# A change to a kernel

A Trainium2 kernel in raw Bass. Each change is traced through the code before it is run; then its result is given, and at the end why.

## The inputs

From the reference program:

~~~python
D_MODEL = 1024
BATCH = 1
SEQ = 512
DEPTH = 1
CTX_LEN = 256
GRID_W = 64
D_MIX = D_MODEL
D_ATTN = D_MIX // 2
D_CONV = D_MIX - D_ATTN
HEAD_DIM = 64
N_Q_HEADS = D_ATTN // HEAD_DIM
N_KV_HEADS = 2
GROUP = N_Q_HEADS // N_KV_HEADS
ROPE_AXIS_DIM = HEAD_DIM // 2
ROPE_THETA = 10000.0
Q_BLOCK = 128
CONV_WIDTH = 31
CONV_PAD = (CONV_WIDTH - 1) // 2
EPS = 1e-6
Q_LO, Q_HI = 0, D_ATTN
K_LO, K_HI = Q_HI, Q_HI + N_KV_HEADS * HEAD_DIM
V_LO, V_HI = K_HI, K_HI + N_KV_HEADS * HEAD_DIM
ZA_LO, ZA_HI = V_HI, V_HI + D_ATTN
GLU_LO, GLU_HI = ZA_HI, ZA_HI + 2 * D_CONV
ZC_LO, ZC_HI = GLU_HI, GLU_HI + D_CONV
D_IN = ZC_HI
N_MIXERS = 2
MIX_WIDTH = 3 * D_MODEL // 4
MEM_WIDTH = D_MODEL - MIX_WIDTH
MEM_HEADS = 4
MEM_HEAD_DIM = MEM_WIDTH // MEM_HEADS
MEM_TOKENS = 256
RWKV_HEADS = MIX_WIDTH // HEAD_DIM
DECAY_LORA = 64
ICLR_LORA = 64
GATE_LORA = 128
RWKV_COLS = 3 * MIX_WIDTH + DECAY_LORA + ICLR_LORA + GATE_LORA
RWKV_IN = RWKV_COLS + MEM_WIDTH
D_FF = 4 * D_MODEL
def setup_inputs(seed=0):
    out = dict(first_inputs(seed))
    for name, value in second_inputs(seed + 1).items():
        if name != "x":
            out[name + "_2"] = value
    return out
def setup_inputs(seed=0):
    import zlib
    import numpy as np
    out = dict(_drawn_inputs(seed))
    spreads = {}
    factors = {'ctx': 3.117,
     'b_mod': 2.964,
     'q_norm_w': 8.0,
     'k_norm_w': 8.0,
     'conv_b': 7.034,
     'conv_ln_w': 3.613,
     'conv_ln_b': 8.0,
     'b_pw': 5.864,
     'mem_norm_g_2': 8.0,
     'mem_q_norm_g_2': 8.0,
     'mem_k_norm_g_2': 8.0,
     'rw_w2_2': 4.837,
     'rw_a0_2': 3.578,
     'rw_k_k_2': 11.239,
     'rw_lnx_g_2': 11.696,
     'rw_lnx_b_2': 55.264,
     'norm_ffn_g_2': 3.637,
     'rw_r_k_2': 3.107}
    for name, (base, spread) in spreads.items():
        noise = np.random.default_rng([zlib.crc32(name.encode()), seed]).standard_normal(out[name].shape)
        drawn = base * np.exp(spread * noise) if base else spread * noise
        out[name] = jnp.asarray(drawn.astype(out[name].dtype))
    for name, factor in factors.items():
        out[name] = (out[name] * factor).astype(out[name].dtype)
    return out
~~~

## The kernel

This version passes the check below. Parts that the changes do not touch are left out, as marked.

~~~python
from contextlib import ExitStack
import numpy as np
import concourse.bass as bass
from concourse import mybir
F32 = mybir.dt.float32
F32R = mybir.dt.float32r
ALU = mybir.AluOpType
ACT = mybir.ActivationFunctionType
AX = mybir.AxisListType.X
P = 128
D = 1024
DK = D // P
S = 512
SC = 256
SM = 256
DH = 64
NQ = 4
CK = 4
TAPS = 31
PAD = (TAPS - 1) // 2
SKEYS = SC + S
KT = SKEYS // P
MT = SM // P
NP = 6
C = 64
NC = S // C
G = 4
NG = NC // G
LEVELS = (2, 4, 8, 16, 32)
FF = 4096 // P
HALVES = 2
FH_TILES = FF // HALVES
DOWN_BLOCKS = FH_TILES // DK
GRID_W = 64
EPS = 1e-6
GN_EPS = 64e-5
DECAY = float(np.exp(-0.5))
KK_LEAST = 1e-24
KK_SCALE = 2.0 ** 16
SIG_MOST = 1e18
RING = 6
SBUF_AT, SBUF_WORDS = 4128, 57344
UNITS = NQ * 2 * (S // P)
MUNITS = 2 * 2 * (S // P)
# ... lines 45 to 50 stand in the diff
VEC = [("norm_w", 8), ("b_shift", 8), ("b_scale", 8), ("b_gate", 8), ("qn", 1), ("kn", 1),
       ("conv_b", 4), ("ln_w", 4), ("ln_b", 4), ("b_pw", 4), ("conv_w", 4 * TAPS), ("mu", 20),
       ("w0", 6), ("a0", 6), ("k_k", 6), ("k_a", 6), ("r_k", 6), ("lnx_g", 6), ("lnx_b", 6),
       ("g_mix", 8), ("g_ffn", 8), ("g_mem", 8), ("mqn", 1), ("mkn", 1), ("cc", 16)]
AT = {}
_n = 0
for _k, _w in VEC:
    AT[_k] = _n
    _n += _w
NVEC = _n
LORA_AT, G2_AT = NVEC, NVEC + 768
NSMALL = NVEC + 2 * 768
MU_WDAD, MU_GD, MU_PAIR = 0, 1, 2
TAB = [("cos", S), ("sin", S), ("reset", S), ("rot", P), ("heads", P), ("ones", P), ("ident", P),
       ("before", P), ("upto", P), ("m1", P)] + [(f"m{b}", P) for b in LEVELS]
TAT = {}
_n = 0
for _k, _w in TAB:
    TAT[_k] = (_n, _w)
    _n += _w
NTAB = _n
BLOCKS = (["kmem0", "kmem1"]
          + [f"shift{k}" for k in range(DK)] + [f"scale{k}" for k in range(DK)] + ["vmem0", "vmem1"]
          + [f"{x}{i}" for i in range(CK) for x in "ag"]
          + ["k", "v"] + [f"q{j}" for j in range(NQ)] + [f"zc{i}" for i in range(CK)]
          + [f"za{j}" for j in range(NQ)] + [f"gate{k}" for k in range(DK)] + ["pw0", "pw1"]
          + [f"out{m}" for m in range(DK)]
          + ["wdad", "gd"] + [f"{x}_{p}" for p in range(NP) for x in "krv"] + ["qm0", "qm1"]
          + [f"mix{m}" for m in range(DK)]
          + [n for h in range(HALVES)
             for n in ([f"up{m}" for m in range(h * FH_TILES, (h + 1) * FH_TILES)]
                       + [f"down{h}_{m}_{b}" for m in range(DK) for b in range(DOWN_BLOCKS)])])
BLOCK_AT = {n: i for i, n in enumerate(BLOCKS)}
IN_BLOCKS = BLOCKS[BLOCK_AT["a0"]:BLOCK_AT["gate0"]]
SPLIT = IN_BLOCKS + [n for n in BLOCKS if n.startswith(("out", "mix", "up", "down"))]
SPLIT_AT = {n: i for i, n in enumerate(SPLIT)}
OUT_ORDER = (4, 5, 6, 7, 0, 1, 2, 3)
CAT_ORDER = (0, 1, 2, 3, 4, 6, 7, 5)
BESIDE_CHAIN = [[("k", 0, 2)], [("k", 2, 4)], [("k", 4, 6)], [("k", 6, DK)], [("r", 0, 1)], [("r", 1, 4)],
                [("r", 4, DK)]]
assert len(BESIDE_CHAIN) == NC - 1 and MU_CHAIN + NC - 1 + 3 == MUNITS + MAHEAD + 1
def beside_chain(p, x):
    return f"{x}_{p + 2}" if p + 2 < NP else {"k": "qm0", "r": "qm1"}[x]
def beside_level(p, b):
    last = {LEVELS[0]: ["gm"], LEVELS[1]: ["gv"], LEVELS[3]: ["gg"]}.get(b, []) if p else []
    following = {LEVELS[1]: ["v"], LEVELS[3]: ["bon"]}.get(b, []) if p + 1 < NP else []
    return [f"{x}_{p - 1}" for x in last] + [f"{x}_{p + 1}" for x in following]
QZ_BLOCKS = [f"q{j}" for j in range(NQ)] + [f"zc{i}" for i in range(CK)] + [f"za{j}" for j in range(NQ)]
def psum_order():
    o = [(n, 1, None) for n in ("mem_sum", "ctx_sum", "kmem0", "kmem1", "hs0", "hs1")]
    rotation = [None]
    def add(*names):
# ... lines 103 to 107 left out
    for n, x in enumerate(QZ_BLOCKS):
# ... lines 109 to 111 left out
        elif n <= NQ:
# ... lines 113 to 115 left out
    for i in range(UNITS + AHEAD + 1):
        if i < UNITS:
            o.append((f"s{i}", 2, pair % 3 * 2))
            pair += 1
        if 0 <= i - AHEAD < UNITS:
            o.append((f"pt{i - AHEAD}", 2, pair % 3 * 2))
# ... lines 122 to 124 left out
        v = i - AHEAD - 1
# ... lines 126 to 137 left out
    for p in range(NP):
# ... lines 139 to 166 left out
        elif not final:
# ... lines 168 to 176 left out
def psum_plan():
    last, count, at, plan = [None] * 8, [0] * 8, 0, {}
    for name, n, pinned in psum_order():
        here = at % 8 if pinned is None else at % 8 % 7 if pinned == ROTATE_7 else pinned
        count[here] += 1
        before = []
        for b in range(here, here + n):
            if last[b] is not None and last[b] not in before:
                before.append(last[b])
            last[b] = name
        assert name not in plan, name
        plan[name] = (here, n, count[here], before)
        at = here + n
    return plan
def last_product(block):
    for g in ("shift", "scale", "gate"):
# ... lines 193 to 196 left out
def build(nc, small, tables, xT, ctxT, memT, weights, outT):
    plan = psum_plan()
    with ExitStack() as ctx:
        room = [SBUF_AT]
        placed = {}
        def sb(name, *shape):
            words = int(np.prod(shape[1:]))
            placed[name] = room[0]
            t = nc.alloc_sbuf_tensor_at(name, list(shape), F32, offset=4 * room[0])
# ... lines 206 to 208 left out
        def over(name, base, at, *shape):
            return nc.alloc_sbuf_tensor_at(name, list(shape), F32R, offset=4 * (placed[base] + at))
        def sem(name):
            return ctx.enter_context(nc.semaphore(name))
# ... lines 213 to 229 left out
        SMALLT = sb("small_temps", P, 256)
# ... lines 231 to 246 left out
        PR = region(8 * S, AHEAD + 1, SKEYS)
        PT = region(8 * S + (AHEAD + 1) * SKEYS, 2, SKEYS)
# ... lines 249 to 273 left out
        MPR = region(inputs + 4 * S, MAHEAD + 1, SM)
        MPT = region(inputs + 6 * S, 2, SM)
        CATH = over("mixed_high", "work", 0, P, DK, S)
        CATL = over("mixed_low", "work", half, P, DK, S)
        SQ2 = region(inputs, DK, S)
        WH = [over("in_weights_high", "work", 0, P, 2, D)]
        WL = [over("in_weights_low", "work", DK * S, P, 2, D)]
        WH.append(over("out_weights_high", "work", 0, P, 2, D))
        WL.append(over("out_weights_low", "work", 16 * S, P, 2, D))
        WH.append(over("weights_high", "work", 2 * FH_TILES * S, P, 2, D))
        WL.append(over("weights_low", "work", 2 * FH_TILES * S + 2 * D, P, 2, D))
        OUTH = over("gated_high", "normed", 0, P, DK, S)
        OUTL = over("gated_low", "work", DK * S, P, DK, S)
        SQ1 = QZ.rearrange("p a b c -> p (a b) c")
        FS = region(0, FH_TILES, S)
        FL = over("hidden_low", "work", 0, P, FH_TILES, S)
        FH = over("hidden_high", "work", FH_TILES * S, P, FH_TILES, S)
        UH = over("normed_high", "mixed", 0, P, DK, S)
        UL = over("normed_low", "normed", 0, P, DK, S)
        assert half + DK * S <= 2 * FH_TILES * S and 2 * FH_TILES * S + 4 * D <= WORKW
        def col(name, i=0, rows=slice(0, P)):
            return SV[rows, AT[name] + i:AT[name] + i + 1]
        def cols(name, i, n):
            return SV[:, AT[name] + i:AT[name] + i + n]
        def tab(name):
            return TB[:, TAT[name][0]:TAT[name][0] + TAT[name][1]]
        def tab4(name):
            return tab(name)[:, None, :].to_broadcast([P, G, P])
        NEG = SMALLT[:, 0:12]
        KA1 = SMALLT[:, 12:18]
        MU1 = SMALLT[:, 18:38]
        SILU_C = SMALLT[:, 38:54].rearrange("p (k w) -> p k w", k=DK)
        SILU_E = SMALLT[:, 54:70]
        ROWMAX, NEGMAX, ROWSUM, ROWINV = (SMALLT[:, 72 + 4 * i:76 + 4 * i] for i in range(4))
        ELC = [SMALLT[:, 96 + i * NC:96 + (i + 1) * NC] for i in range(2)]
        full = [sem(f"psum_full{b}") for b in range(8)]
        free = [sem(f"psum_free{b}") for b in range(8)]
        slot = [sem(f"slot_loaded{i}") for i in range(RING)]
        tables_in, small_in, mem_in, x_in, ctx_in = map(
            sem, ("tables_in", "small_in", "mem_in", "x_in", "ctx_in"))
        token_tables_in = sem("token_tables_in")
        mod_block_used = sem("mod_block_used")
        squares, rstd, normed = sem("squares_ready"), sem("rstd_ready"), sem("normed_ready")
        res_squares = sem("residual_squares_ready")
        c_exp, c_den, c_sig, c_ready = map(sem, ("c_exp", "c_den", "c_sigmoid", "c_silu_ready"))
        mod_ready = sem("modulation_ready")
        consts_ready = sem("derived_columns_ready")
        sig_exp, sig_den, sig_out = map(sem, ("sigmoid_exp", "sigmoid_denominator", "sigmoid_ready"))
        head_sq, head_rs = sem("head_squares_ready"), sem("head_rstd_ready")
        q_ready, k_ready = sem("q_ready"), sem("k_ready")
        zeroed = sem("zeroed")
        negmax, probs_scaled, pt_used = sem("negmax_ready"), sem("probs_scaled"), sem("row_sums")
        conv_out, conv_sq, conv_rs, conv_ln, conv_act = map(
            sem, ("conv_out", "conv_squares", "conv_rstd", "conv_normed", "conv_act"))
        partial = sem("shift_partial")
        inverse_ready = sem("inverse_sums_ready")
        low_used = sem("tanh_placed")
        scan_done, exps_done = sem("log_decays_ready"), sem("decays_ready")
        kk_sq, kk_rs, bonus_in = sem("kk_squares"), sem("kk_rstd"), sem("bonus_in")
        bd_ready, v_ready = sem("a_b_blocks_ready"), sem("v_blocks_ready")
        k_blocks, r_ready, key_step, gn_done = map(sem, ("k_blocks_ready", "r_blocks_ready", "key_step", "gn_done"))
        x_first = sem("inverse_started")
        gn_sq, gn_rs = sem("gn_squares"), sem("gn_rstd")
        w_high, w_low, half_used = map(sem, ("weights_high_ready", "weights_low_ready", "first_down_block_used"))
        cat_high, cat_low = sem("mixed_high_ready"), sem("mixed_low_ready")
        out_high, out_low = sem("gated_high_ready"), sem("gated_low_ready")
        u_high, u_low = sem("normed_high_ready"), sem("normed_low_ready")
        h_relu, h_high, h_low = map(sem, ("hidden_relu", "hidden_high_ready", "hidden_low_ready"))
        out_stored = sem("out_stored")
        act_step, vec_step = sem("act_step"), sem("vec_step")
        def bank(name, w=None, rows=slice(0, P)):
            b, n, _, _ = plan[name]
            return psum[rows, b * S:b * S + (w or n * S)]
        def bank4(name):
            return bank(name).rearrange("p (g t) -> p g t", g=G)
        def is_full(name):
            return full[plan[name][0]], plan[name][2]
        def is_free(name):
            return free[plan[name][0]], plan[name][2]
        def group(q):
            return 0 if q < SPLIT_AT["out0"] else 1 if q < SPLIT_AT["mix0"] else 2
        def split_used(q):
            name = SPLIT[q]
            if not name.startswith("down"):
                return is_full({"k": "kx", "v": "vx"}.get(name, name))
            product, b = name.rsplit("_", 1)
            if int(b) == DOWN_BLOCKS - 1:
                return is_full(product)
            firsts = [n for n in SPLIT if n.startswith("down") and not n.endswith(f"_{DOWN_BLOCKS - 1}")]
            return half_used, firsts.index(name) + 1
        def full_inc(ins, name):
            ins.then_inc(full[plan[name][0]], 1)
        def free_inc(ins, name):
            ins.then_inc(free[plan[name][0]], 1)
        sigmoids = ([(f"g{i}", True, is_free(f"a{i}")) for i in range(CK)]
                    + [(f"zc{i}", False, is_free(f"zc{i}")) for i in range(CK)]
                    + [(f"za{j}", False, is_free(f"za{j}")) for j in range(NQ)]
                    + [(f"conv{i}", False, (conv_act, i + 1)) for i in range(CK)]
                    + [("wd", False, (low_used, 1)), ("gd_sig", False, None)]
                    + [(f"{x}_{p}", True, None) for p in range(NP) for x in "wA"])
        sig_at, kept = {}, 0
        for n, (name, frees, _) in enumerate(sigmoids):
            kept += not frees
            sig_at[name] = (n, is_free(name) if frees else (sig_exp, kept))
        heads = ([("kmem0", is_free("kmem0")), ("kmem1", is_free("kmem1")), ("kx", (k_ready, 1)),
                  ("kc", is_free("kc"))] + [(f"q{j}", (q_ready, j + 1)) for j in range(NQ)]
                 + [("qm0", is_free("qm0")), ("qm1", is_free("qm1"))])
        head_at = {name: n for n, (name, _) in enumerate(heads)}
        block = ctx.enter_context(nc.Block())
        @block.sync
        def _(sp):
            sp.dma_start(MEM, memT).then_inc(mem_in, 16)
            sp.dma_start(TB[:, 3 * S:], tables[:, 3 * S:]).then_inc(tables_in, 16)
            sp.dma_start(SV[:], small).then_inc(small_in, 16)
            sp.dma_start(CTX, ctxT).then_inc(ctx_in, 16)
            mod_seen = 0
            for b, name in enumerate(BLOCKS):
                if b == BLOCK_AT["shift4"]:
                    sp.dma_start(X[:], xT).then_inc(x_in, 16)
                if b == BLOCK_AT["scale4"]:
                    sp.dma_start(TB[:, 0:3 * S], tables[:, 0:3 * S]).then_inc(token_tables_in, 16)
                if b >= RING:
                    before = last_product(BLOCKS[b - RING])
                    if before in SPLIT_AT and BLOCKS[b - RING] not in ("k", "v"):
                        sp.wait_ge(w_low, SPLIT_AT[before] + 1)
                    elif before is None:
                        mod_seen += 1
                        sp.wait_ge(mod_block_used, mod_seen)
                    else:
                        sp.wait_ge(*is_full(before))
                sp.dma_start(ring[:, b % RING, :], weights[b]).then_inc(slot[b % RING], 16)
            for m in range(DK):
                sp.wait_ge(*is_free(f"down{HALVES - 1}_{m}"))
                sp.dma_start(outT[:, m, :], X[:, m, :]).then_inc(out_stored, 16)
            sp.wait_ge(out_stored, 16 * DK)
        @block.gpsimd
        def _(pool):
            pool.memset(GLU, 0.0).then_inc(zeroed, 1)
            pool.memset(QZ, 0.0).then_inc(zeroed, 1)
            pool.wait_ge(*is_free(f"out{DK - 1}"))
            pool.memset(TZ, 0.0).then_inc(zeroed, 1)
            pool.wait_ge(*is_full("h1_sum"))
            for z in (ABD, BBD, KBD, RBD[0], VBD, H[0][:, 0, :]):
                pool.memset(z, 0.0).then_inc(zeroed, 1)
# ... lines 418 to 436 left out
        def _(pe):
            order = iter(psum_order())
            def take(name, w=None, rows=slice(0, P)):
                assert next(order)[0] == name, name
                for before in plan[name][3]:
                    pe.wait_ge(*is_free(before))
# ... lines 443 to 516 left out
            modulation("scale")
            modulation_turn("shift", MODROW[0])
            modulation_turn("scale", MODROW[1])
# ... lines 520 to 540 left out
            out = take("v_lo", SC)
            for t in range(SC // P):
                for k in range(DK):
                    last = pe.matmul(out[:, t * P:(t + 1) * P], CTX[:, k, t * P:(t + 1) * P],
                                     wt[:, k * P:(k + 1) * P], start=k == 0, stop=k == DK - 1)
            full_inc(last, "v_lo")
            for n, x in enumerate(QZ_BLOCKS):
                in_product(x, x)
                if n == 0:
                    pe.wait_ge(*is_free("vx"))
                    out = take("v_hi")
                    for t in range(S // P):
                        last = pe.transpose(out[:, t * P:(t + 1) * P], RS[:, 0, t * P:(t + 1) * P], tab("ident"))
                    full_inc(last, "v_hi")
                elif n <= NQ:
                    head_sums(3 + n)
                    rotate(n, f"q{n - 1}")
            def turn(name, tiles, src):
                out = take(name, tiles * P)
                for t in range(tiles):
                    last = pe.transpose(out[:, t * P:(t + 1) * P], src[:, t * P:(t + 1) * P], tab("ident"))
                full_inc(last, name)
            def beside_attention(i):
                name = BESIDE_ATTENTION.get(i)
                if name == "gate_t":
                    modulation_turn("gate", MODROW[0])
                if name == "cmean":
                    pe.wait_ge(conv_out, CK)
                    sum_over("cmean", lambda k: CV[:, k, :], CK, S)
                if name == "cvar":
                    pe.wait_ge(conv_sq, 1)
                    sum_over("cvar", lambda k: SQ[:, k, :], CK, S)
                if name in [f"pw{n}" for n in range(CK)]:
                    n = int(name[2])
                    pe.wait_ge(conv_act, CK)
                    wt = loaded(f"pw{n // 2}")
                    out = take(name)
                    for k in range(CK):
                        at = (n % 2 * CK + k) * P
                        last = pe.matmul(out, wt[:, at:at + P], CV[:, k, :], start=k == 0, stop=k == CK - 1)
                    full_inc(last, name)
            modulation("gate")
            pe.wait_ge(k_ready, 1)
            pe.wait_ge(*is_free("kc"))
            pe.wait_ge(*is_free("v_hi"))
            for i in range(UNITS + AHEAD + 1):
                if i < UNITS:
                    j, h, qt = i // 8, i // 4 % 2, i % 4
                    pe.wait_ge(q_ready, j + 1)
                    s = take(f"s{i}")
                    q = QZ[:, h, j, qt * P:(qt + 1) * P]
                    pe.matmul(s[:, 0:S], q, KTT[:, 0:S], start=True, stop=True)
                    full_inc(pe.matmul(s[:, S:SKEYS], q, KTT[:, S:SKEYS], start=True, stop=True), f"s{i}")
                v = i - AHEAD
                if 0 <= v < UNITS:
                    pe.wait_ge(probs_scaled, v + 1)
                    turn(f"pt{v}", KT, PR[:, v % (AHEAD + 1), :])
                beside_attention(i)
                v = i - AHEAD - 1
                if v >= 0:
                    j, h, qt = v // 8, v // 4 % 2, v % 4
                    if v % 8 == 0:
                        o = take(f"o{j}")
                    pe.wait_ge(*is_free(f"pt{v}"))
                    for t in range(KT):
                        last = pe.matmul(o[h * DH:(h + 1) * DH, qt * P:(qt + 1) * P],
                                         VT[:, t, h * DH:(h + 1) * DH],
                                         PT[:, v % 2, t * P:(t + 1) * P], start=t == 0, stop=t == KT - 1)
                    if v % 8 == 7:
                        full_inc(last, f"o{j}")
            def gated_tile(n, k):
                pe.wait_ge(out_low, n + 1)
            for m in range(DK):
                full_inc(split_product(f"out{m}", take(f"out{m}"), lambda k: OUTH[:, k, :], lambda k: OUTL[:, k, :],
                                       order=OUT_ORDER, each=gated_tile if m == 0 else None), f"out{m}")
            sum_over("h1_sum", lambda k: SQ1[:, k, :], DK, S, each=(res_squares, 1))
            project("wdad", "wdad", lambda k: U[:, k, :], each=(normed, 3 + DK))
            project("gd", "gd", lambda k: U[:, k, :])
            def memory_unit(i):
                if i < MUNITS:
                    j, h, qt = i // 8, i // 4 % 2, i % 4
                    pe.wait_ge(*is_free(f"qm{j}"))
                    one(f"e{i}", QMZ[:, h, j, qt * P:(qt + 1) * P], KMEM[:, j, :], SM)
                v = i - MAHEAD
                if 0 <= v < MUNITS:
                    pe.wait_ge(probs_scaled, UNITS + v + 1)
                    turn(f"et{v}", MT, MPR[:, v % (MAHEAD + 1), :])
                v = i - MAHEAD - 1
                if v >= 0:
                    j, h, qt = v // 8, v // 4 % 2, v % 4
                    if v % 8 == 0:
                        outs["mo"] = take(f"mo{j}")
                    pe.wait_ge(*is_free(f"et{v}"))
                    for t in range(MT):
                        last = pe.matmul(outs["mo"][h * DH:(h + 1) * DH, qt * P:(qt + 1) * P],
                                         VMEM[:, t, (2 * j + h) * DH:(2 * j + h + 1) * DH],
                                         MPT[:, v % 2, t * P:(t + 1) * P], start=t == 0, stop=t == MT - 1)
                    if v % 8 == 7:
                        full_inc(last, f"mo{j}")
            outs = {}
            def project_part(name, lo, hi):
                x = name[0]
                wt = loaded(name)
                if lo == 0:
                    outs[x] = take(name)
                for k in range(lo, hi):
                    last = pe.matmul(outs[x], wt[:, k * P:(k + 1) * P], U[:, k, :], start=k == 0, stop=k == DK - 1)
                if hi == DK:
                    full_inc(last, name)
            def low_rank(p):
                pe.wait_ge(low_used, 1)
                for x, src in (("w", TZ[:, 0, :]), ("A", TZ[:, 1, :])):
                    one(f"{x}_{p}", SV[:, LORA_AT + p * P:LORA_AT + (p + 1) * P], src)
            def kk_sum(p):
                pe.wait_ge(kk_sq, p + 1)
                one(f"kks_{p}", tab("heads"), HS[:, 0, :])
            def bonus_sum(p):
                pe.wait_ge(bonus_in, p + 1)
                one(f"bon_{p}", tab("heads"), T2)
            def gn_mean(p):
                pe.wait_ge(*is_free(f"y_{p}_{NG - 1}"))
                one(f"gm_{p}", tab("heads"), CAT[:, p, :])
            def gn_square(p):
                pe.wait_ge(gn_sq, p + 1)
                one(f"gv_{p}", tab("heads"), HS[:, 1, :])
            def gate_low_rank(p):
                pe.wait_ge(sig_out, sig_at["gd_sig"][0] + 1)
                one(f"gg_{p}", SV[:, G2_AT + p * P:G2_AT + (p + 1) * P], SGD)
            def four(name, *terms):
                out = take(name).rearrange("p (g t) -> p g t", g=G)
                for c in range(G):
                    for n, (stationary, moving) in enumerate(terms):
                        last = pe.matmul(out[:, c, :], stationary[:, c, :], moving[:, c, :],
                                         start=n == 0, stop=n == len(terms) - 1)
                full_inc(last, name)
            def turn4(name, src):
                out = take(name).rearrange("p (g t) -> p g t", g=G)
                for c in range(G):
                    last = pe.transpose(out[:, c, :], src[:, c, :], tab("ident"))
                full_inc(last, name)
# ... lines 681 to 690 left out
            for p in range(NP):
# ... lines 692 to 706 left out
                for b in LEVELS:
# ... lines 708 to 724 left out
                    if p == NP - 1:
                        memory_unit(2 * LEVELS.index(b))
# ... lines 727 to 735 left out
                    if p == NP - 1:
                        memory_unit(2 * LEVELS.index(b) + 1)
# ... lines 738 to 788 left out
                elif p + 1 < NP:
# ... lines 790 to 817 left out
        def _(act):
# ... lines 819 to 823 left out
            def rms(name, out, w, scale, eps, done):
                act.wait_ge(*is_full(name))
                free_inc(act.activation(out, bank(name, w), ACT.Ln, bias=eps, scale=scale), name)
                act.wait_ge(*is_free(name))
                act.activation(out, out, ACT.Exp, scale=-0.5).then_inc(done, 1)
            def sigmoid(name, src, out=None, bias=0.0, scale=-1.0, rows=slice(0, P)):
# ... lines 830 to 833 left out
                act.activation(e, src, ACT.Exp, bias=bias, scale=scale).then_inc(exp_done[0], 1)
                act.wait_ge(sig_den, n + 1)
                link(act.activation(e, e, ACT.Ln))
                act.activation(e if out is None else out, e, ACT.Exp, scale=-1.0).then_inc(sig_out, 1)
# ... lines 838 to 840 left out
            def head_squares(name, w=S, weight=None, rot_before=None):
# ... lines 842 to 844 left out
                if weight is not None:
                    if rot_before is not None:
                        act.wait_ge(*is_free(rot_before))
                    free_inc(act.activation(QW[:, 0:w], bank(name, w), ACT.Copy, scale=weight), name)
# ... lines 849 to 853 left out
            def copy_out(name, out, w=None, before=None):
# ... lines 855 to 862 left out
            act.activation(SILU_E, cols("cc", 0, 2 * DK), ACT.Exp, scale=-1.0).then_inc(c_exp, 1)
# ... lines 864 to 867 left out
            act.activation(SILU_E, SILU_E, ACT.Exp, scale=-1.0).then_inc(c_sig, 1)
# ... lines 869 to 880 left out
            rms("x_sum", RS[:, 0, :], S, 1.0 / D, EPS, rstd)
            modulation_rows("scale", MODROW[1])
            def weights_high(q):
                first = q < 2 or group(q) != group(q - 2)
                if not first:
                    act.wait_ge(*split_used(q - 2))
                elif group(q) == 0:
                    act.wait_ge(*is_full("x_sum"))
                elif group(q) == 1:
                    act.wait_ge(*is_full("cvar"))
                else:
                    act.wait_ge(*is_full(f"y_{NP - 1}_{NG - 1}"))
                b = BLOCK_AT[SPLIT[q]]
                act.wait_ge(slot[b % RING], 16 * (b // RING + 1))
                act.activation(WH[group(q)][:, q % 2, :], ring[:, b % RING, :], ACT.Copy).then_inc(w_high, 1)
            weights_high(0)
            weights_high(1)
            for k in range(DK):
                act.wait_ge(normed, 2 + k)
                act.activation(UH[:, k, :], U[:, k, :], ACT.Copy).then_inc(u_high, 1)
            copy_out("vmem", VMEM.rearrange("p a b -> p (a b)"))
            for n, x in enumerate(IN_BLOCKS):
                if n + 2 < len(IN_BLOCKS):
                    weights_high(n + 2)
                if x[0] == "g":
                    act.wait_ge(*is_full(x))
                    sigmoid(x, bank(x))
                if x == "k":
                    head_norm("kx", weight=col("kn"))
                    head_norm("kc", SC)
                if x == "v":
                    copy_out("vx", RS[:, 0, :])
                    flat = VT.rearrange("p a b -> p (a b)")
                    copy_out("v_lo", flat[:, 0:SC], SC)
                if x == "q0":
                    copy_out("v_hi", flat[:, SC:SKEYS], S)
                if x[0] == "q":
                    head_squares(x, weight=col("qn"), rot_before=f"rot{x[1]}")
                if n > SPLIT_AT["q0"] and n <= SPLIT_AT["q0"] + NQ:
                    head_rstd(IN_BLOCKS[n - 1])
                if x[0] == "z":
                    act.wait_ge(*is_full(x))
                    sigmoid(x, bank(x))
            def exp_scores(i, base, s_name, t_name, probs, n, w):
                act.wait_ge(negmax, base + i + 1)
                if i >= n:
                    act.wait_ge(*is_full(f"{t_name}{i - n}"))
                free_inc(act.activation(probs[:, i % n, :], bank(f"{s_name}{i}", w), ACT.Exp,
                                        bias=NEGMAX[:, i % 4:i % 4 + 1], scale=DH ** -0.5,
                                        accum_out=ROWSUM[:, i % 4:i % 4 + 1]), f"{s_name}{i}")
            act.wait_ge(q_ready, NQ)
            modulation_rows("gate", MODROW[0])
# ... lines 933 to 940 stand in the diff
                    copy_out(f"pt{i - AHEAD}", PT[:, i % 2, :], SKEYS)
                if i == 14:
                    act.wait_ge(*is_free("cmean"))
                    act.activation(SQ[:, 0:CK, :], CV, ACT.Square).then_inc(conv_sq, 1)
                if i == 16:
                    rms("cvar", RS[:, 1, :], S, 1.0 / (CK * P), EPS, conv_rs)
                if 18 <= i < 18 + CK:
                    act.wait_ge(conv_ln, i - 17)
                    sigmoid(f"conv{i - 18}", CV[:, i - 18, :])
            weights_high(SPLIT_AT["out0"])
            weights_high(SPLIT_AT["out0"] + 1)
            for k in OUT_ORDER:
                act.wait_ge(*is_free(f"o{k}" if k < NQ else f"pw{k - NQ}"))
                act.activation(OUTH[:, k, :], CAT[:, k, :], ACT.Copy).then_inc(out_high, 1)
            for m in range(DK):
                if m + 2 < DK:
                    weights_high(SPLIT_AT["out0"] + m + 2)
                act.wait_ge(*is_free(f"out{m}"))
                act.activation(SQ1[:, m, :], X[:, m, :], ACT.Square).then_inc(res_squares, 1)
            rms("h1_sum", RS[:, 0, :], S, 1.0 / D, EPS, rstd)
            def shift_start(name, n, out):
                act.wait_ge(*is_full(name))
                act.activation(out, bank(name), ACT.Copy, scale=MU1[:, n:n + 1]).then_inc(partial, 1)
            act.wait_ge(consts_ready, 1)
            shift_start("wdad", MU_WDAD, T1)
            shift_start("gd", MU_GD, T2)
            act.wait_ge(*is_free("wdad"))
            sigmoid("wd", T1[0:DH, :], scale=-2.0, rows=slice(0, DH))
            act.wait_ge(*is_free("gd"))
            sigmoid("gd_sig", T2, out=SGD)
            def memory_unit(i):
                if i < MUNITS:
                    exp_scores(i, UNITS, "e", "et", MPR, MAHEAD + 1, SM)
                if 0 <= i - MAHEAD < MUNITS:
                    copy_out(f"et{i - MAHEAD}", MPT[:, (i - MAHEAD) % 2, :], SM)
            def pair_inputs(p):
                if p:
                    act.wait_ge(bd_ready, p)
                    act.wait_ge(r_ready, p)
                for i, (x, out) in enumerate((("w", EL), ("A", AV))):
                    act.wait_ge(*is_full(f"{x}_{p}"))
                    sigmoid(f"{x}_{p}", bank(f"{x}_{p}"), out=out, bias=NEG[:, i * NP + p:i * NP + p + 1])
                shift_start(f"k_{p}", MU_PAIR + 3 * p, K0)
                act.wait_ge(scan_done, p + 1)
                act.activation(T1, T1, ACT.Exp, scale=-DECAY)
                link(act.activation(EL, LG, ACT.Exp, scale=-DECAY))
                act.activation(LG, LG, ACT.Exp, scale=DECAY).then_inc(exps_done, 1)
                act.wait_ge(*is_free(f"k_{p}"))
                if p:
                    act.wait_ge(*is_full(f"kks_{p - 1}"))
                act.activation(HS[:, 0, :], K0, ACT.Square, scale=col("k_k", p)).then_inc(kk_sq, 1)
                shift_start(f"r_{p}", MU_PAIR + 3 * p + 1, R0)
                act.wait_ge(*is_free(f"kks_{p}"))
                link(act.activation(HR[:, 0, :], HR[:, 0, :], ACT.Ln, scale=KK_SCALE))
                act.activation(HR[:, 0, :], HR[:, 0, :], ACT.Exp, scale=-0.5,
# ... lines 996 to 1016 left out
            for p in range(NP):
# ... lines 1018 to 1020 left out
                for b in LEVELS:
                    for g in range(NG):
                        copy_out(f"xt{b}_{p}_{g}", XT[g])
                    if p == NP - 1:
                        memory_unit(2 * LEVELS.index(b))
                        memory_unit(2 * LEVELS.index(b) + 1)
# ... lines 1027 to 1037 left out
                elif p + 1 < NP:
# ... lines 1039 to 1081 left out
        def _(vec):
# ... lines 1083 to 1129 left out
            modulation_columns("scale", 1, "b_scale")
# ... lines 1131 to 1161 left out
            def convolve(i, lo, hi):
                vec.wait_ge(*is_free(f"a{i}"))
                sums = (CV[:, i, :], CT)
                for t in range(lo, hi):
# ... lines 1166 to 1173 left out
                    elif t == 1:
# ... lines 1175 to 1192 left out
                rotary(1 + j, 4 + j)
                vec.tensor_tensor(QZ[0:DH, 0, j, :], T1[0:DH, :], HR[0:DH, j % 2, :], ALU.mult)
                vec.tensor_tensor(QZ[DH:P, 1, j, :], T1[DH:P, :], HR[DH:P, j % 2, :], ALU.mult).then_inc(q_ready, 1)
            taps = 0
            for n, x in enumerate(IN_BLOCKS):
                if n + 2 < len(IN_BLOCKS):
                    weights_low(n + 2)
                if x[0] == "g":
                    glu(int(x[1]))
                if x == "k":
                    vec.wait_ge(token_tables_in, 16)
                    vec.wait_ge(*is_free("kx"))
                    rotary(0, 2)
                    vec.tensor_tensor(KTT[:, SC:SKEYS], T1, HR[:, 0, :], ALU.mult).then_inc(k_ready, 1)
                    vec.wait_ge(head_rs, 4)
                    free_inc(scaled_product(KTT[:, 0:SC], bank("kc", SC), col("kn"), HR[:, 1, 0:SC]), "kc")
                    vec.wait_ge(zeroed, 2)
                if n > SPLIT_AT["q0"] and n <= SPLIT_AT["q0"] + NQ:
                    queries(int(IN_BLOCKS[n - 1][1]))
                if x[0] == "z":
                    denominator(x)
                    s = sigmoid_of(x)
                    out = ZC if x[1] == "c" else ZA
                    free_inc(vec.tensor_tensor(out[:, int(x[2]), :], bank(x), s, ALU.mult), x)
                more = min(IN_TAPS[n], CK * TAPS - taps)
                while more:
                    lo = taps % TAPS
                    hi = min(lo + more, TAPS)
                    convolve(taps // TAPS, lo, hi)
                    taps += hi - lo
                    more -= hi - lo
            convolve(2, taps - 2 * TAPS, TAPS)
            def row_max(i, s_name, w):
                vec.wait_ge(*is_full(f"{s_name}{i}"))
                one = slice(i % 4, i % 4 + 1)
                link(vec.tensor_reduce(ROWMAX[:, one], bank(f"{s_name}{i}", w), AX, ALU.max))
                vec.tensor_scalar(NEGMAX[:, one], ROWMAX[:, one], -DH ** -0.5, None, ALU.mult).then_inc(negmax, 1)
            def divide(i, s_name, probs, n):
                vec.wait_ge(*is_free(f"{s_name}{i}"))
                one = slice(i % 4, i % 4 + 1)
                link(vec.reciprocal(ROWINV[:, one], ROWSUM[:, one]))
                vec.tensor_scalar(probs[:, i % n, :], probs[:, i % n, :], ROWINV[:, one], None,
                                  ALU.mult).then_inc(probs_scaled, 1)
            def gated_heads(j):
                vec.wait_ge(*is_full(f"o{j}"))
                free_inc(vec.tensor_tensor(CAT[:, j, :], bank(f"o{j}"), ZA[:, j, :], ALU.mult), f"o{j}")
            vec.wait_ge(*is_free("za3"))
            for i in range(UNITS + 1):
                if 24 <= i < 24 + CK:
                    n = i - 24
                    vec.wait_ge(*is_full(f"pw{n}"))
                    free_inc(scaled_product(CAT[:, NQ + n, :], bank(f"pw{n}"), col("b_pw", n), ZC[:, n, :], ALU.add),
# ... lines 1245 to 1254 stand in the diff
                    convolve(3, 3 * i, min(3 * i + 3, TAPS))
                if i == 4:
                    modulation_columns("gate", 2, "b_gate")
                if 13 <= i < 15:
                    vec.wait_ge(*is_full("cmean"))
                    for n in range(2 * (i - 13), 2 * (i - 12)):
                        ins = scaled_sum(CV[:, n, :], bank("cmean"), -1.0 / (CK * P), CV[:, n, :])
                    if i == 14:
                        free_inc(ins, "cmean")
                if 17 <= i < 17 + CK:
                    n = i - 17
                    vec.wait_ge(conv_rs, 1)
                    link(scaled_product(CV[:, n, :], CV[:, n, :], col("ln_w", n), RS[:, 1, :]))
                    vec.tensor_scalar(CV[:, n, :], CV[:, n, :], col("ln_b", n), None, ALU.add).then_inc(conv_ln, 1)
                if 19 <= i < 19 + CK:
                    n = i - 19
                    denominator(f"conv{n}")
                    s = sigmoid_of(f"conv{n}")
                    vec.tensor_tensor(CV[:, n, :], CV[:, n, :], s, ALU.mult).then_inc(conv_act, 1)
            gated_heads(NQ - 1)
            vec.wait_ge(conv_out, CK)
            weights_low(SPLIT_AT["out0"])
            for n, k in enumerate(OUT_ORDER):
                vec.wait_ge(out_high, n + 1)
                vec.tensor_tensor(OUTL[:, k, :], CAT[:, k, :], OUTH[:, k, :].bitcast(F32), ALU.subtract
                                  ).then_inc(out_low, 1)
            weights_low(SPLIT_AT["out0"] + 1)
            vec.wait_ge(*is_free("gate_t"))
            for m in range(DK):
                if m + 2 < DK:
                    weights_low(SPLIT_AT["out0"] + m + 2)
                vec.wait_ge(*is_full(f"out{m}"))
                free_inc(scaled_sum(X[:, m, :], bank(f"out{m}"), MOD[:, 2, m, 0:1], X[:, m, :]), f"out{m}")
            def normalise(n, row, gain, behind=None):
                vec.wait_ge(rstd, n)
                for k in range(DK + 1):
                    if k < DK:
                        scaled_product(U[:, k, :], X[:, k, :], col(gain, k), RS[:, row, :]).then_inc(normed, 1)
                    if k and behind:
                        behind(k - 1)
            normalise(4, 0, "g_mix")
            def shift_end(name, n, m, out):
                vec.wait_ge(partial, n)
                return scaled_sum(out[:, 1:S], bank(name)[:, 0:S - 1], col("mu", m), out[:, 1:S])
            free_inc(shift_end("wdad", 1, MU_WDAD, T1), "wdad")
            vec.wait_ge(*is_free("wdad"))
            vec.wait_ge(zeroed, 3)
            vec.tensor_copy(TZ[DH:P, 1, :], T1[DH:P, :])
            free_inc(shift_end("gd", 2, MU_GD, T2), "gd")
            denominator("wd", slice(0, DH))
            s = sigmoid_of("wd", slice(0, DH))
            vec.tensor_scalar(TZ[0:DH, 0, :], s, 2.0, -1.0, ALU.mult, ALU.add).then_inc(low_used, 1)
# ... lines 1307 to 1317 left out
            def memory_unit(i):
# ... lines 1319 to 1322 left out
                if 1 <= i <= MUNITS:
                    divide(i - 1, "e", MPR, MAHEAD + 1)
            def pair_input(p, x):
                i = "krv".index(x)
# ... lines 1327 to 1413 left out
            for p in range(NP):
                for g in range(NG):
                    vec.wait_ge(*is_full(f"nt_{p}_{g}"))
                    free_inc(vec.tensor_tensor(NT[g], bank4(f"nt_{p}_{g}"), tab4("before"), ALU.mult), f"nt_{p}_{g}")
# ... lines 1418 to 1422 left out
                for x, out, mask in (("mak", MAK, "before"), ("mrb", MRB, "upto"), ("mrk", MRK, "upto")):
# ... lines 1424 to 1427 left out
                for b in LEVELS:
# ... lines 1429 to 1434 left out
                    if p == NP - 1:
                        memory_unit(2 * LEVELS.index(b))
# ... lines 1437 to 1449 left out
                    if p == NP - 1:
                        memory_unit(2 * LEVELS.index(b) + 1)
# ... lines 1452 to 1507 left out
                elif p + 1 < NP:
# ... lines 1509 to 1540 left out
def tables_of_shapes():
# ... lines 1542 to 1561 left out
    t["before"] = same & (r < c)
# ... lines 1563 to 1574 left out
def kernel(**inputs):
# ... lines 1576 to 1589 left out
    def block(name):
# ... lines 1591 to 1595 left out
        for i, g in enumerate(("shift", "scale", "gate")):
# ... lines 1597 to 1606 left out
        if name[1:2] == "_":
            at = "krv".index(name[0])
# ... lines 1609 to 1675 left out
~~~

## The check

Each version is built for the chip and then run in the instruction-level simulator with its race detector on. The run must end, and the outputs must be finite and agree with the reference within bounds. A version can fail by a data race, a semaphore race, a deadlock, NaN or inf, wrong values, a read of memory that it has not written, or a refusal by the build. The simulator fills memory that was never written with NaN and refuses most reads of bytes that still belong to an earlier tile.

## Change 1, to the kernel above

~~~diff
--- before.py
+++ after.py
@@ -45,6 +45,7 @@
 MU_CHAIN = 2 * len(LEVELS)
 ROTATE_7 = -1
 AHEAD = 2
+SCALAR_DIVIDES = list(range(0, 24, 2))
 MAHEAD = 3
 IN_TAPS = [0] + [5] * 8 + [9, 6, 2, 2, 2, 1, 3, 4, 4, 4, 4, 3, 3]
 BESIDE_ATTENTION = {3: "gate_t", 12: "cmean", 16: "cvar", 23: "pw0", 24: "pw1", 25: "pw2", 26: "pw3"}
@@ -933,8 +934,8 @@
             for i in range(UNITS + AHEAD):
                 if i < UNITS:
                     exp_scores(i, 0, "s", "pt", PR, AHEAD + 1, SKEYS)
-                if 1 <= i <= UNITS:
-                    act.wait_ge(inverse_ready, i)
+                if i - 1 in SCALAR_DIVIDES:
+                    act.wait_ge(inverse_ready, SCALAR_DIVIDES.index(i - 1) + 1)
                     act.activation(PR[:, (i - 1) % (AHEAD + 1), :], PR[:, (i - 1) % (AHEAD + 1), :], ACT.Copy,
                                    scale=ROWINV[:, (i - 1) % 4:(i - 1) % 4 + 1]).then_inc(probs_scaled, 1)
                 if i >= AHEAD:
@@ -1245,10 +1246,12 @@
                              f"pw{n}")
                 if i < UNITS:
                     row_max(i, "s", SKEYS)
-                if i:
+                if i - 1 in SCALAR_DIVIDES:
                     vec.wait_ge(*is_free(f"s{i - 1}"))
                     one = slice((i - 1) % 4, (i - 1) % 4 + 1)
                     vec.reciprocal(ROWINV[:, one], ROWSUM[:, one]).then_inc(inverse_ready, 1)
+                elif i:
+                    divide(i - 1, "s", PR, AHEAD + 1)
                 if i >= 8 + AHEAD + 1 and (i - AHEAD - 1) % 8 == 0:
                     gated_heads((i - AHEAD - 1) // 8 - 1)
                 if i <= 10:
~~~

### Trace

1. The diff's hunks in order.
 - Constants: `SCALAR_DIVIDES = list(range(0, 24, 2))`, that is 0, 2, ..., 22, twelve units.
 - ScalarE attention loop: the scaling of `PR[:, (i - 1) % 3, :]` by `ROWINV` now runs only for listed units, with `inverse_ready` waited at list index + 1. It still increments `probs_scaled`.
 - VectorE loop: a bare reciprocal with `inverse_ready` remains for listed units. Others call `divide(i - 1, "s", PR, AHEAD + 1)`, which does the reciprocal, scales `PR` in place and increments `probs_scaled`.

2. Are the counts consistent? `UNITS` = 4 * 2 * 4 = 32. ScalarE adds 12 to `probs_scaled` and VectorE adds 20, so attention still ends at 32. The memory units' `UNITS + v + 1` keeps its base. For `inverse_ready`, VectorE increments at units 0, 2, ..., 22. ScalarE waits 1 at i = 1, 2 at i = 3 and 12 at i = 23, so each wait names the right reciprocal. Uses of it in left-out lines cannot be judged.

3. Can it stall? At ScalarE i = 3 the order is exp 3, scale 2, then the copy of `pt1`. That copy needs `probs_scaled` >= 2, which comes from VectorE's divide 1 at i = 2. Divide 1 needs only `is_free("s1")`, posted by exp 1. At i = 26 the copy of `pt24` needs count 25; VectorE divides 24 at i = 25, after `pw0` and `pw1`, which PE issues at its trips 23 and 24. The last divide, of unit 31, is at VectorE i = 32. No cycle shows in these lines.

4. Are the operands legal and written? `divide` uses `tensor_scalar` from SBUF to SBUF with a [128, 1] scalar, and `link` stands between the reciprocal and its use, the wait the Trainium skill's VectorE page requires for a same-engine read after write. `ROWSUM` and `PR` come from exp i - 1, whose increment frees `s{i-1}`, and `divide` waits for that. These operands have a writer and a wait.

5. Which increment does PE's wait mean? PE does `pe.wait_ge(probs_scaled, v + 1)` and then `turn(f"pt{v}", ..., PR[:, v % (AHEAD + 1), :])`. Before the change one engine made all 32 increments, in unit order. Now unit 0 belongs to ScalarE and unit 1 to VectorE, so the count means "v + 1 units" only if something orders the two.

6. First trips, ScalarE: exp 0; then i = 1: exp 1 (frees `s1`), wait `inverse_ready` >= 1, scale 0, increment. VectorE: i = 1: row_max 1, wait free `s0`, reciprocal 0; i = 2: row_max 2, wait free `s1`, reciprocal 1, scale 1, increment.
 Does anything in VectorE's i = 2 wait for scale 0? `s1` is freed by exp 1, which precedes scale 0 on ScalarE. Row_max 2 needs `s2` full. PE issues `s2` before `turn("pt0")` in its trip i = 2, and `s0`, `s1`, `s2` take three different bank pairs before `pt0` comes in `psum_order`. So neither wait implies scale 0. The Trainium skill's overview states that engines run in parallel and synchronize only through semaphores.

7. Hence PE's wait for v = 0, `probs_scaled` >= 1, can be met by ScalarE's scale 0 or by VectorE's divide 1. In the second case PE transposes `PR` slot 0 while ScalarE may still be rewriting it in place, so unnormalised rows could enter `pt0`. That typical durations may favour ScalarE does not order them.

8. Does the opposite order close itself? Scale 2 follows exp 3, which waits `negmax` >= 4 from row_max 3; VectorE issues that after divide 1. That direction is tied.
 In a middle trip, divide 3 at VectorE i = 4 needs `s4` full and `s3` free. PE issues `s4` after `pt1`, which waits only for count 2, and exp 3 precedes scale 2 on ScalarE. So divide 3 and scale 2 are unordered too, and the wait for count 3 at v = 2 is ambiguous. The pattern repeats up to units 22 and 23. From unit 24 on only VectorE increments.

9. Weighing: counts, indices, operands and progress hold. The fault is one semaphore counted by two engines without order between an even unit and the next odd one. It does not depend on a particular timing to be visible to a race detector, since the missing order is structural. The stale or concurrent read of `PR` is its consequence and depends on which increment lands first. The forecast is a semaphore race on `probs_scaled`, met first at PE's wait for count 1, with a data race on `PR` as second candidate.

Verdict before the run: it fails with a semaphore race (chance of passing: 5 in 100).

### Result

The version failed with a semaphore race.

~~~text
SemaphoreRace: DVE (I-9415) increments semaphore 148:probs_scaled from 1 to 2 and is not ordered after PE (I-1326)'s wait for it >= 1, which can be met by Activation (I-7547) (incremented it to 1) and also by this update: on hardware the wait may pass after either.
~~~

## Trying a fix

Steps 5 to 7 found it: `probs_scaled` (148) is counted by Activation I-7547, scale 0, and DVE I-9415, divide 1; PE I-1326 waits for 1. Each engine needs its own count, and the memory units' base must drop by the twelve ScalarE units.

~~~diff
--- before.py
+++ after.py
@@ -325,4 +325,5 @@
         zeroed = sem("zeroed")
         negmax, probs_scaled, pt_used = sem("negmax_ready"), sem("probs_scaled"), sem("row_sums")
+        scalar_scaled = sem("scalar_scaled")
         conv_out, conv_sq, conv_rs, conv_ln, conv_act = map(
             sem, ("conv_out", "conv_squares", "conv_rstd", "conv_normed", "conv_act"))
@@ -595,5 +596,8 @@
                 v = i - AHEAD
                 if 0 <= v < UNITS:
-                    pe.wait_ge(probs_scaled, v + 1)
+                    if v in SCALAR_DIVIDES:
+                        pe.wait_ge(scalar_scaled, SCALAR_DIVIDES.index(v) + 1)
+                    else:
+                        pe.wait_ge(probs_scaled, v + 1 - len([u for u in SCALAR_DIVIDES if u < v]))
                     turn(f"pt{v}", KT, PR[:, v % (AHEAD + 1), :])
                 beside_attention(i)
@@ -625,5 +629,5 @@
                 v = i - MAHEAD
                 if 0 <= v < MUNITS:
-                    pe.wait_ge(probs_scaled, UNITS + v + 1)
+                    pe.wait_ge(probs_scaled, UNITS - len(SCALAR_DIVIDES) + v + 1)
                     turn(f"et{v}", MT, MPR[:, v % (MAHEAD + 1), :])
                 v = i - MAHEAD - 1
@@ -938,5 +942,5 @@
                     act.wait_ge(inverse_ready, SCALAR_DIVIDES.index(i - 1) + 1)
                     act.activation(PR[:, (i - 1) % (AHEAD + 1), :], PR[:, (i - 1) % (AHEAD + 1), :], ACT.Copy,
-                                   scale=ROWINV[:, (i - 1) % 4:(i - 1) % 4 + 1]).then_inc(probs_scaled, 1)
+                                   scale=ROWINV[:, (i - 1) % 4:(i - 1) % 4 + 1]).then_inc(scalar_scaled, 1)
                 if i >= AHEAD:
                     copy_out(f"pt{i - AHEAD}", PT[:, i % 2, :], SKEYS)
~~~

Each semaphore now has one incrementing engine in unit order, so every PE wait names its own unit: `scalar_scaled` reaches 12, `probs_scaled` 20, and memory waits start at 21. VectorE's waits stay those of the passing kernel, so a new stall is unlikely. The remaining risks are a left-out line that counts `probs_scaled` or `inverse_ready` to 32, and the one extra semaphore; the numbers near 148 leave room below 256. Chance of passing: 91 in 100.

The patched version passed the check.

The run confirms that separate counts remove the race, and no second fault showed; it was not run on a chip. The patch cures the fault and keeps the 12/20 split and its overlap, at the cost of one semaphore. The four hunks were run together only; none was tried alone. "Each engine needs its own count" is stricter than the rule: one count would also serve if the two engines' increments were ordered in unit order. "VectorE's waits stay those of the passing kernel" is loose: for the odd units and from 24 on, `divide` also puts `link` between reciprocal and scaling. That twenty is the attention total; memory divides count on.

## Why change 1 failed

The message names PE's wait for at least 1, scale 0, which met it, and divide 1, which could also meet it. For PE's waits for at least a count here, where each increment is 1, a further increment is safe only when ordered after the wait or after the increments that the wait counted. Divide 1 is ordered after neither.

Before the change ScalarE made every attention increment in program order, so each later one followed those already counted.

Results on a chip could be wrong (not run): if divide 1 lands first, PE can transpose `PR` slot 0 while ScalarE is still rewriting it.

The trace in hindsight. The forecast was right. Steps 6 and 7 decided it, and the result bears them out.

The counts hold when recounted: 12 and 20 increments, sum 32; `inverse_ready` waits 1, 2 and 12; `negmax` >= 4 for exp 3.

Step 3's "Divide 1 needs only `is_free("s1")`" is true of the wait inside `divide` alone: VectorE runs `row_max` 2 first, which waits for `s2` full, as step 6 says. That adds no cycle, because PE issues `s2` before `pt0`.

Step 4 rests on `link`, whose body is left out, and step 6 on `convolve`, partly left out. The result settles the ambiguity at value 1 only; the later pairs of step 8 follow from the code and were not reported. The data race on `PR` named as second candidate is absent from the patched version, because PE waits on the owning engine's semaphore.

To carry over. When work that one engine counted on a semaphore is split between two engines, check whether each count still names one unit: unless the two engines' increments are ordered, a wait for n can be met by the wrong unit's increment.
